# A change to a kernel

A Trainium2 kernel in Tile. Each change is traced through the code before it is run; then its result is given, and at the end why.

## The inputs

From the reference program:

~~~python
D_MODEL = 1024
BATCH = 1
SEQ = 1024
DEPTH = 1
MLA_HEADS = 8
MLA_Q_LORA = 256
MLA_KV_LORA = 128
MLA_NOPE_DIM = 64
MLA_ROPE_DIM = 32
MLA_V_DIM = 64
ROPE_THETA = 10000.0
Q_BLOCK = 128
SC_DIM = 256
SC_WIDTH = 3
SSD_HEADS = 4
SSD_HEAD_DIM = 64
SSD_GROUPS = 2
SSD_STATE = 128
SSD_CONV_WIDTH = 4
SSD_CHUNK = 128
FFN_DIM = 2816
FFN_CONV_WIDTH = 3
NORM_EPS = 1e-6
MLA_QK_DIM = MLA_NOPE_DIM + MLA_ROPE_DIM
MLA_OUT = MLA_HEADS * MLA_V_DIM
SSD_DIM = SSD_HEADS * SSD_HEAD_DIM
SSD_CONV_DIM = SSD_DIM + 2 * SSD_GROUPS * SSD_STATE
SSD_IN = SSD_DIM + SSD_CONV_DIM + SSD_HEADS
IN_WIDTHS = (MLA_Q_LORA, MLA_KV_LORA, MLA_ROPE_DIM, SC_DIM, SC_DIM, SC_DIM, SSD_IN)
IN_SPLITS = tuple(int(v) for v in np.cumsum(IN_WIDTHS)[:-1])
D_IN = sum(IN_WIDTHS)
D_MIX = MLA_OUT + SC_DIM + SSD_DIM
N_HEADS_A = 4
HEAD_DIM_A = 64
W_A = N_HEADS_A * 2 * HEAD_DIM_A
N_HEADS_B = 4
HEAD_DIM_B = D_MODEL // 8
W_B = N_HEADS_B * HEAD_DIM_B
CONV_W = 4
MLSTM_CHUNK = 64
EPS = 1e-6
def setup_inputs(seed=0):
    out = dict(first_inputs(seed))
    for name, value in second_inputs(seed + 1).items():
        if name != "x":
            out[name + "_2"] = value
    return out
def setup_inputs(seed=0):
    import zlib
    import numpy as np
    out = dict(_drawn_inputs(seed))
    spreads = {}
    factors = {'norm_ffn_pre': 2.82,
     'norm_ffn_post': 11.037,
     'mla_q_norm': 8.0,
     'mla_kv_norm': 8.0,
     'ssd_conv_b': 7.781,
     'ssd_dt_bias': 22.368,
     'ssd_norm': 30.112,
     'norm_a_2': 111.666,
     'norm_b_2': 96.828,
     'ssd_a_log': 8.0,
     'ffn_conv_b': 4.972,
     'norm_post_2': 13.955}
    for name, (base, spread) in spreads.items():
        noise = np.random.default_rng([zlib.crc32(name.encode()), seed]).standard_normal(out[name].shape)
        drawn = base * np.exp(spread * noise) if base else spread * noise
        out[name] = __import__('jax').numpy.asarray(drawn.astype(out[name].dtype))
    for name, factor in factors.items():
        out[name] = (out[name] * factor).astype(out[name].dtype)
    return out
~~~

## The kernel

This version passes the check below. Parts that the changes do not touch are left out, as marked.

~~~python
# ... lines 1 to 6 stand in the diff
from concourse import mybir
from concourse.masks import make_identity
from concourse._compat import with_exitstack
F32 = mybir.dt.float32
F32R = mybir.dt.float32r
BF16 = mybir.dt.bfloat16
I32 = mybir.dt.int32
# ... lines 14 to 17 left out
P = 128
S = 1024
D = 1024
# ... lines 21 to 26 left out
def tile_two_blocks(ctx: ExitStack, tc: tile.TileContext, A: dict, out: bass.AP):
# ... lines 28 to 31 left out
    sm = ctx.enter_context(tc.tile_pool(name="small", bufs=6))
    wp = ctx.enter_context(tc.tile_pool(name="wts", bufs=6))
    ap = ctx.enter_context(tc.tile_pool(name="arena", bufs=33))
    dp = ctx.enter_context(tc.tile_pool(name="dram", bufs=1, space=bass.MemoryType.DRAM))
    uid = [0]
    def nm(s):
        uid[0] += 1
        return f"{s}_{uid[0]}"
    def act_tile(shape, s="t", dt=F32):
        return ap.tile(shape, dt, tag="a", name=nm(s))
    def ex_tile(shape, s="ex"):
        return ap.tile(shape, F32, tag="ex", name=nm(s), bufs=4)
    def pt_tile(shape, s="pT", dt=F32):
        return ap.tile(shape, dt, tag="pT", name=nm(s), bufs=5)
    def ss_tile(shape, s="ss"):
        return ap.tile(shape, F32, tag="ssw", name=nm(s), bufs=2)
    def small(n, s="s"):
        return sm.tile([P, n], F32, tag=f"s{n}", name=nm(s))
    def mm(o, l, r, start, stop, onto=False):
        nc.tensor.matmul(o, l, r, start=start, stop=stop, skip_group_check=onto)
    def pipeline(n, stages):
        for i in range(n + max(l for l, _ in stages)):
            for lag, f in stages:
                if 0 <= i - lag < n:
                    f(i - lag)
# ... lines 57 to 74 left out
    def rstd_of(ss, n, inv, s="r"):
        r = small(n, s)
        nc.gpsimd.tensor_scalar(out=r, in0=ss, scalar1=inv, scalar2=EPS, op0=ALU.mult, op1=ALU.add)
        nc.gpsimd.tensor_tensor(out=r, in0=r, in1=nhalf.to_broadcast([P, n]), op=ALU.pow)
        return r
    def bcast(src_row, n, dst, eng=None):
        (eng or nc.gpsimd).dma_start(out=dst, in_=src_row.partition_broadcast(P) if len(src_row.shape) == 1 else src_row.to_broadcast([P, n]))
    def gain_tile(name, mk=None, eng=None):
        g = (mk or act_tile)([P, D], "g")
        bcast(A[name], D, g, eng)
        return g
    def hl_tile(shape, s="w", dt=F32R):
        return wp.tile(shape, dt, tag="hl", name=nm(s))
    def raw_tile(shape, s="raw", dt=F32):
        return wp.tile(shape, dt, tag="raw", name=nm(s), bufs=2)
    def split(raw, hi, lo, eng=nc.vector):
        nc.scalar.copy(hi, raw)
        eng.tensor_tensor(out=lo, in0=raw, in1=hi.bitcast(F32), op=ALU.subtract)
    last_load = [None]
    def wunit(srcs, kt, n, arena=False, mk_raw=None, eng=nc.vector):
        mk = act_tile if arena else hl_tile
        raw = (mk_raw or raw_tile)([P, kt, n])
        o = 0
        for s in srcs:
            w = s.shape[1]
            last_load[0] = nc.sync.dma_start(out=raw[:, :, o:o + w], in_=s.rearrange("(k p) n -> p k n", p=P))
            o += w
        hi, lo = mk([P, kt, n], "whi", F32R), mk([P, kt, n], "wlo", F32R)
        split(raw, hi, lo, eng)
        return hi, lo
    class HT:
        def __init__(self):
            self.t = {}
        def put(self, hf, j):
            if (hf, j) not in self.t:
                self.t[hf, j] = (act_tile([P, 2, 512], "hh", F32R), act_tile([P, 2, 512], "hl", F32R))
            return self.t[hf, j]
        def hi(self, hf, k):
            return self.t[hf, k // 2][0][:, k % 2, :]
        def lo(self, hf, k):
            return self.t[hf, k // 2][1][:, k % 2, :]
    def norm_stages(get, gain, H, mk=None, on_pool=0):
# ... lines 117 to 123 stand in the diff
        def n2(t):
            xt, xn, r = st[t]
            if 2 < t < on_pool:
                nc.scalar.mul(xn, xt, r)
                nc.gpsimd.tensor_tensor(out=xn, in0=xn, in1=gain, op=ALU.mult)
            else:
                nc.vector.scalar_tensor_tensor(out=xn, in0=xt, scalar=r, in1=gain, op0=ALU.mult, op1=ALU.mult)
        def n3(t):
            hf, o = t // 4, (t % 4) * P
            xn = st.pop(t)[1]
            if callable(H):
                return H(t, xn)
            for q in range(2):
                pt = p_tr([P, 4, P])
                for k in range(4):
                    nc.tensor.transpose(out=pt[:, k, :], in_=xn[:, (4 * q + k) * P:(4 * q + k + 1) * P], identity=ident)
                for j in range(2):
                    hi, lo = H.put(hf, 2 * q + j)
                    nc.scalar.copy(hi[:, :, o:o + P], pt[:, 2 * j:2 * j + 2, :])
                    nc.vector.tensor_tensor(out=lo[:, :, o:o + P], in0=pt[:, 2 * j:2 * j + 2, :],
                                            in1=hi[:, :, o:o + P].bitcast(F32), op=ALU.subtract)
        return n1, n2, n3
    tr_tag = ["tp", 2]
    def p_tr(shape=None):
        return ps.tile(shape or [P, 512], F32, tag=tr_tag[0], name=nm("tp"), bufs=tr_tag[1])
    hooks = []
    def halfway():
        if hooks:
            hooks.pop()()
# ... lines 153 to 162 left out
    def tm_mm(o, units, H, t, some=range(8)):
        hf, c = t // 4, (t % 4) * P
        ks = []
        for hi, lo in units:
            for k in range(hi.shape[1]):
# ... lines 168 to 174 left out
    class Pairs:
# ... lines 176 to 178 left out
        def __init__(self, w, cols, B, place, start=((3, 7), (1, 2), (6, 4, 5))):
            self.w, self.cols, self.B, self.place = w, cols, B, place
            self.raw, self.lhs, self.u = {}, {}, {}
            self.made = self.done = self.ready = 0
            self.seq = [(p, n) for ns in start for p in range(2) for n in ns]
            self.seq += [(p, n) for p in range(2, len(cols)) for n in (3, 7, 1, 2, 6, 4, 5)]
            self.hold = len(self.seq)
        def load(self, p):
            self.raw[p] = {}
            for q, c0 in zip((1, 3), self.cols[p]):
                r = act_tile([P, 8, P], "raw")
                nc.sync.dma_start(out=r, in_=self.w[:, c0:c0 + P].rearrange("(k p) n -> p k n", p=P))
                self.raw[p][q], self.raw[p][q + 1] = r[:, 0:4, :], r[:, 4:8, :]
        def sums(self, p, eng):
            r = self.raw[p]
            for n, x, y, op in (("S1", 3, 4, ALU.add), ("S2", "S1", 1, ALU.subtract), ("S4", 2, "S2", ALU.subtract), ("S3", 1, 3, ALU.subtract)):
                r[n] = self.place(p, n) or pt_tile([P, 4, P], n)
# ... lines 196 to 200 left out
        def operand(self, p, n):
            if n in (3, 7, 6, 5) and "S1" not in self.raw[p]:
                self.sums(p, nc.vector)
            x = self.raw[p][{1: 1, 2: 2, 4: 4, 5: "S1", 6: "S2", 7: "S3", 3: "S4"}[n]]
            w = self.lhs[p, n] = hl_tile([P, 2, 4, P], "w")
            nc.scalar.copy(w[:, 0], x)
            nc.vector.tensor_tensor(out=w[:, 1], in0=x, in1=w[:, 0].bitcast(F32), op=ALU.subtract)
            if 0 < p < len(self.cols) - 1:
# ... lines 209 to 218 left out
        def u_tile(self, n="u"):
            self.made += 1
            return (ss_tile if self.made % 3 == 0 else ex_tile)([P, S], n)
        def pieces(self, pt):
# ... lines 223 to 225 left out
            w = self.lhs.pop((p, n))
# ... lines 227 to 232 left out
                    yield
            u = self.u
            m = {2: 3, 3: 3, 7: 7}.get(n)
            if m and (p, m) not in u:
                u[p, m] = self.u_tile()
            if n == 1:
# ... lines 239 to 244 stand in the diff
                nc.scalar.copy(f(1, 0), pt)
            elif n == 2:
# ... lines 247 to 258 stand in the diff
        def step(self, pt):
            for _ in self.pieces(pt):
                pass
            return self.seq[self.done - 1]
        def result(self, p, which):
            return self.u.pop((p, (3, 7)[which]))
        def run(self, ps, done, also={}):
            due = []
            while self.done < len(self.seq):
                p, n = self.step(ps.tile([P, 512], F32, tag="m", name=nm("m")))
                if due:
                    due.pop(0)()
# ... lines 271 to 276 left out
    def tm_weights(w, cols, kc, arena=False):
        units = []
        n = sum(c1 - c0 for c0, c1 in cols)
        k = 0
        while k < 8:
            kk = min(kc, 8 - k)
            units.append(wunit([w[k * P:(k + kk) * P, c0:c1] for c0, c1 in cols], kk, n, arena))
            k += kk
        return units
    sc_bufs = [4]
    def p_sc():
        return ps.tile([P, 512], F32, tag="sc", name=nm("sc"), bufs=sc_bufs[0])
    def soft_scores(st, key, products, n, scale, least=P):
        pts, mx = [], small(2, "mx")
        for b in range(0, n, 512):
            w = min(512, n - b)
            c = max(w, least)
            pt = p_sc()
# ... lines 295 to 301 left out
        nb = small(1, "nb")
# ... lines 303 to 305 left out
    def soft_exp(st, key, ex, scale):
        pts, nb = st[key]
        sums = small(2, "sum")
        for i, (pt, b, w) in enumerate(pts):
            nc.scalar.activation(out=ex[:, b:b + w], in_=pt[:, 0:w], func=AF.Exp, scale=scale, bias=nb, accum_out=sums[:, i:i + 1])
        st[key] = (ex, sums, len(pts))
    def soft_rs(st, key):
# ... lines 313 to 315 left out
        rs = small(1, "rs")
        nc.vector.reciprocal(out=rs, in_=sums[:, 0:1])
        return ex, rs
    c1 = ExitStack()
    cp1 = c1.enter_context(tc.tile_pool(name="const1", bufs=1))
    wd = A["ffn_w_down"][0]
    KH = 11
    TX, TY = [[dp.tile([P, D], F32, name=f"{n}{k}") for k in range(KH)] for n in ("tx", "ty")]
    def down_sums():
        st = {}
        lo, hi = slice(0, 512), slice(512, 1024)
        tt = lambda o, x, y, op: nc.gpsimd.tensor_tensor(out=o, in0=x, in1=y, op=op)
        def load(k):
            st[k] = x, y = ex_tile([P, D], "wx"), ex_tile([P, D], "wy")
            with tc.issue_after(last_load[0].ins):
                nc.sync.dma_start(out=x, in_=wd[k * P:(k + 1) * P, :])
                nc.sync.dma_start(out=y, in_=wd[(KH + k) * P:(KH + k + 1) * P, :])
        def sums(k):
            x, y = st[k]
            tt(y[:, hi], y[:, hi], x[:, hi], ALU.subtract)
            tt(x[:, hi], x[:, hi], x[:, lo], ALU.subtract)
            tt(x[:, lo], y[:, hi], x[:, lo], ALU.add)
            tt(y[:, lo], y[:, lo], x[:, lo], ALU.subtract)
        def store(k):
            for dst, t_ in zip((TX[k], TY[k]), st.pop(k)):
                nc.sync.dma_start(out=dst, in_=t_)
        for i in range(KH + 2):
            for lag, f in ((2, store), (0, load), (1, sums)):
                if 0 <= i - lag < KH:
                    f(i - lag)
            yield
    feat = cp.tile([P, 14 * 8 + 4 * 44], F32, name="feat")
    with tc.tile_pool(name="psA", bufs=3, space=PSUM) as ps:
# ... lines 349 to 363 left out
        H1 = HT()
        xts = {}
        def load_x(t):
            xts[t] = ex_tile([P, D], "x")
            nc.sync.dma_start(out=xts[t], in_=x_in[t * P:(t + 1) * P, :])
        def tmp_tile(shape, s="tmp", dt=F32):
            return hl_tile(shape, s, dt) if s != 'g' else raw_tile(shape)
# ... lines 371 to 373 left out
        g_pre = tmp_tile([P, D], "g")
        bcast(A["norm_mix_pre"], D, g_pre, nc.sync)
        raws = []
        for k in range(4):
            raws.append(act_tile([P, 2, 420], "rawA"))
# ... lines 379 to 383 left out
        bcA = act_tile([P, 1024], "bcA")
# ... lines 385 to 387 left out
        bcast(A["ssd_dt_bias"], 4, bcA[:, 640:644], nc.sync)
        bcast(A["ssd_a_log"], 4, bcA[:, 644:648], nc.sync)
        bcast(A["ssd_d"], 4, bcA[:, 648:652], nc.sync)
        cqT = [(act_tile([P, 2, 512], "cqh", F32R), act_tile([P, 2, 512], "cql", F32R)) for _ in range(2)]
        ckT = (act_tile([P, S], "ckh", F32R), act_tile([P, S], "ckl", F32R))
        dtr = cp1.tile([P, 8, 4], F32, name="dtr")
# ... lines 394 to 400 stand in the diff
        sa = {}
        def a_mm(t):
            pt = ps.tile([P, 1024], F32, tag="p2", name=nm("pA"))
            tm_mm(pt[:, :420], uA, H1, t)
            sa[t] = [pt]
        def a_sq(t):
            pt = sa[t][0]
            cn = pt_tile([P, 384], "cn")
            ss = small(2)
            nc.scalar.activation(out=cn[:, 0:256], in_=pt[:, 0:256], func=AF.Square, accum_out=ss[:, 0:1])
            nc.scalar.activation(out=cn[:, 256:384], in_=pt[:, 256:384], func=AF.Square, accum_out=ss[:, 1:2])
            nc.vector.tensor_scalar(out=ss[:, 1:2], in0=ss[:, 1:2], scalar1=2.0, scalar2=None, op0=ALU.mult)
            r = rstd_of(ss, 2, 1.0 / 256)
            sa[t] += [cn, r]
        def a_nm(t):
# ... lines 416 to 420 left out
            tmp = small(32, "krt")
# ... lines 422 to 428 left out
        def a_tr(t):
            hf, o = t // 4, (t % 4) * P
            pt, cn, r, kr = sa.pop(t)
# ... lines 432 to 444 left out
        def rotary():
# ... lines 446 to 467 left out
            nc.scalar.activation(out=tt, in_=ang, func=AF.Abs)
            nc.vector.tensor_scalar(out=tt, in0=tt, scalar1=-1.0, scalar2=math.pi / 2, op0=ALU.mult, op1=ALU.add)
            nc.scalar.activation(out=c_tm, in_=tt, func=AF.Sin)
        def rotary_q():
            cst = ss_tile([P, 8, P], "cst")
# ... lines 473 to 508 left out
        def split_uA(ks):
            for k in ks:
                uA.append((act_tile([P, 2, 420], "uAh", F32R), act_tile([P, 2, 420], "uAl", F32R)))
                nc.scalar.copy(uA[k][0], raws[k])
                (nc.gpsimd if k % 2 else nc.vector).tensor_tensor(out=uA[k][1], in0=raws[k], in1=uA[k][0].bitcast(F32), op=ALU.subtract)
        zs = [act_tile([P, 4, 256], "zs") for _ in range(2)]
        def z_mm(t):
            pt = ps.tile([P, 1024], F32, tag="p2", name=nm("pz"))
            tm_mm(pt[:, :256], uz, H1, t)
# ... lines 518 to 520 left out
        def ahead(t):
            if t + 4 < NT:
                load_x(t + 4)
            if t == 1:
                uz.extend(tm_weights(w_in, [(1184, 1440)], 4))
# ... lines 526 to 531 left out
        n1(0)
        n2(0)
        split_uA(range(2))
        n3(0)
        split_uA(range(2, 4))
        rotary()
        n1 = skip0(n1)
        n2 = skip0(n2)
        n3 = skip0(n3)
        uz, rot = [], []
        pipeline(NT, [(3, a_nm), (0, n1), (1, n2), (1, n3), (2, a_mm), (1, ahead), (2, a_sq), (3, a_tr), (3, z_mm)])
        mix = {}
        def mix_alloc(j):
            mix[j] = [act_tile([P, 2, 512], "mix") for _ in range(2)]
# ... lines 546 to 550 left out
        def fm_unit(w, c0, H):
            u = ahead_w.pop(c0)
# ... lines 553 to 561 left out
        def p_ss():
            return ps.tile([P, 512], F32, tag=ss_tag[0], name=nm("ss"), bufs=ss_tag[1])
        g = {}
        for n_ in ("dt", "adt", "dfs", "dte", "dec", "tm"):
            g[n_] = cp1.tile([P, 8, 4], F32, name=f"ssd_{n_}")
# ... lines 567 to 601 left out
        def s_a(i):
            c, gi = ssteps[i]
            cs = slice(c * P, (c + 1) * P)
            xsT, BT = xbc[gi], xbc[2 + gi]
            w1 = ss_tile([P, 8, P], "ssw")
            Bt, xdt, xdte, xsD = [w1[:, k, :] for k in range(4)]
            w2 = ss_tile([P, 8, P], "ssw")
            sd[i] = (w1, w2)
            for e in range(2):
                h = 2 * gi + e
                nc.vector.tensor_scalar(out=w2[:, e, :], in0=triU, scalar1=g["adt"][:, c, h:h + 1], scalar2=None, op0=ALU.mult)
# ... lines 613 to 623 left out
        def s_b(i):
# ... lines 625 to 627 left out
            w1, w2 = sd[i]
# ... lines 629 to 635 left out
        def s_c(i):
            w1, w2 = sd[i]
            nc.gpsimd.tensor_tensor(out=w2[:, 4:6, :], in0=w2[:, 2:4, :], in1=w1[:, 4, :].unsqueeze(1).to_broadcast([P, 2, P]), op=ALU.mult)
        def s_d(i):
# ... lines 640 to 642 left out
            w1, w2 = sd[i]
# ... lines 644 to 668 left out
        def s_e(c):
            y = zs[c // 4][:, c % 4, :]
            junk = pt_tile([P, 256], "junk")
            ss = small(1)
# ... lines 673 to 685 left out
        NQ = 8
# ... lines 687 to 693 left out
        def load_kv():
            raw = ex_tile([P, 8, 2, 64], "rawkv")
# ... lines 696 to 703 left out
        def load_q(g):
            raw = raw_tile([P, 2, 4, P])
# ... lines 706 to 792 left out
        for q in range(ns):
            fast = q < NQ
            t0 = 2 * q if fast else 2 * NQ + 4 * (q - NQ)
# ... lines 796 to 808 left out
        cols = [1440 + m * P for m in (0, 2, 4, 1, 3, 5)] + [c0 + i * P for i in range(2) for c0 in (672, 928, 416)]
# ... lines 810 to 812 left out
        for n_, m in enumerate((0, 2, 4)):
# ... lines 814 to 820 left out
        for n_, f in enumerate(dense):
# ... lines 822 to 830 left out
            if n_ in (7, 8):
                load_q(n_ - 7)
                k_tiles(n_ - 7, 0)
    with ExitStack() as ph:
# ... lines 835 to 840 left out
        at = {}
# ... lines 842 to 846 left out
        def a_exp(i, e):
            soft_exp(at, (i, e), ex_tile([P, S]), MLA_SCALE)
# ... lines 849 to 853 left out
        def a_tp(i, e):
            pr, qt = asteps[i]
            ex = at.pop((i, e))[0]
            tl = []
            for b in range(0, qt + 1, 4):
# ... lines 859 to 862 left out
                pT = pt_tile([P, 4, P])
# ... lines 864 to 875 left out
        def a_out(i):
            pr, qt = asteps[i]
            o = (qt % 4) * P
            nc.scalar.copy(mix[pr // 2][qt // 4][:, pr % 2, o:o + P], at.pop(i)[:, 0:P])
        na = len(asteps)
        ss_tag[:] = ["ss", 1]
# ... lines 882 to 914 left out
    x1d = dp.tile([S, D], F32, name="x1d")
    x2d = dp.tile([S, D], F32, name="x2d")
    with ExitStack() as ph:
# ... lines 918 to 920 left out
        def load_out(wname, k0, eng=lambda k: nc.vector):
            return [wunit([A[wname][0][k * P:(k + 1) * P, :]], 1, 1024, arena=k >= k0, mk_raw=act_tile, eng=eng(k)) for k in range(8)]
        def out_proj(mixed, uo, gain, src, dst, extra, order, late=()):
            st = {}
            def o_split(t):
                c = slice((t % 4) * P, (t % 4 + 1) * P)
                sh = [pt_tile([P, 4, P], "sh", F32R) for _ in range(2)]
                sl = act_tile([P, 8, P], "sl", F32R)
# ... lines 929 to 934 left out
            def o_mm(t):
                sh, sl = st[t]
                last = dst is out2 and t == order[-1]
                c2 = [slice(n * 512, (n + 1) * 512) for n in range(2)]
                pt = [p2()] * 2 if not last else [p2() for _ in range(2)]
# ... lines 940 to 945 left out
                st[t] = (c2, pt, last)
            def o_post(t):
                c2, pt, last = st[t]
                xt = ex_tile([P, D], "xr")
                nc.gpsimd.dma_start(out=xt, in_=src[t * P:(t + 1) * P, :])
                o = [ex_tile([P, D], "xo")] * 2 if not last else [ex_tile([P, D], "xo") for _ in range(2)]
                s2 = small(2)
                ss = [small(1) for _ in range(2)] if last else [s2[:, n:n + 1] for n in range(2)]
                for n, c in enumerate(c2):
                    nc.scalar.activation(out=o[n][:, c], in_=pt[n][:, c], func=AF.Square, accum_out=ss[n])
                    nc.vector.tensor_tensor(out=o[n][:, c], in0=pt[n][:, c], in1=gain[:, c], op=ALU.mult)
                nc.gpsimd.tensor_tensor(out=ss[0], in0=ss[0], in1=ss[1], op=ALU.add)
                r = rstd_of(ss[0], 1, 1.0 / D)
                for n, c in enumerate(c2):
                    nc.vector.scalar_tensor_tensor(out=o[n][:, c], in0=o[n][:, c], scalar=r, in1=xt[:, c], op0=ALU.mult, op1=ALU.add)
                    if last:
                        (nc.sync, nc.scalar)[n].dma_start(out=dst[t * P:(t + 1) * P, c], in_=o[n][:, c])
                if not last:
                    nc.gpsimd.dma_start(out=dst[t * P:(t + 1) * P, :], in_=o[0])
                st[t] = o
            pipeline(NT, [(lag, lambda i, f=f: f(order[i])) for lag, f in extra(lambda t: st.pop(t)[0]) + [(0, o_split), (1, o_mm), (1, o_post)] + late])
        uo = load_out("w_out", 3, lambda k: (nc.gpsimd, nc.vector)[k % 2])
        g_post = gain_tile("norm_mix_post", ss_tile)
        g_ffn = gain_tile("norm_ffn_pre", ss_tile)
        HB = {}
        xp = ph.enter_context(tc.tile_pool(name="ffn_x", bufs=1))
        def block_put(key, j):
            if (key, j) not in HB:
                HB[key, j] = (act_tile([P, 2, 512], "hh", F32R), act_tile([P, 2, 512], "hl", F32R))
# ... lines 975 to 980 left out
        def to_blocks(t, xn):
            c = slice((t % 4) * P, (t % 4 + 1) * P)
            pts = []
            for q in range(2):
                pt = p_tr([P, 4, P])
                for k in range(4):
                    nc.tensor.transpose(out=pt[:, k, :], in_=xn[:, (4 * q + k) * P:(4 * q + k + 1) * P], identity=ident)
                pts.append(pt)
            for j in range(2):
                v1, v2 = [pt[:, 2 * j:2 * j + 2, :] for pt in pts]
                if t >= 4:
                    if j not in T1:
                        T1[j] = raw_tile([P, 2, 512])
                    nc.scalar.copy(T1[j][:, :, c], v1)
                    block_split("22", j, v2, c)
                    t3 = pt_tile([P, 2, P], "t3")
# ... lines 997 to 1002 left out
        def to_ffn(get):
            n1, n2, n3 = norm_stages(get, g_ffn, to_blocks)
            return [(2, lead), (3, lead), (3, n2), (3, n3), (2, n1)]
        T2 = []
        def blocks(c):
            f = lambda key, j: [x.bitcast(F32)[:, :, c] for x in HB[key, j]]
            tt = lambda eng, o, x, y, op: eng.tensor_tensor(out=o, in0=x, in1=y, op=op)
            for j in range(2):
                if j == len(T2):
                    T2.append(ex_tile([P, 2, 512], "T2"))
                (h2, l2), t1, t2 = f("22", j), T1[j][:, :, c], T2[j][:, :, c]
                block_split("T1", j, t1, c)
                tt(nc.vector, t2, h2, t1, ALU.subtract)
                tt(nc.vector, t2, t2, l2, ALU.add)
                block_split("T2", j, t2, c)
                h2, l2 = f("21", j)
                tt(nc.gpsimd, t2, h2, t2, ALU.subtract)
                tt(nc.gpsimd, t2, t2, l2, ALU.add)
                block_split("T4", j, t2, c)
        up = Pairs(A["ffn_w_up"][0], [(p * P, 2816 + p * P) for p in range(22)], HB, lambda p, n: xp.tile([P, 4, P], F32, name="S1") if (p, n) == (1, "S1") else None)
        def lead(t):
            if t == 3:
                pt = p2()
                for e in range(2):
                    up.step(pt[:, e * 512:(e + 1) * 512])
        out_proj(mix, uo, g_post, x_in, x1d, to_ffn, (4, 5, 6, 7, 0, 1, 2, 3), [(1, lambda t: up.prime() if t == 3 else None)])
    gd = [dp.tile([P, S], F32, name=f"gd{m}") for m in range(22)]
    w2 = A["w_in_2"][0]
    H3 = HT()
    groups = [(2 * i, min(2, KH - 2 * i)) for i in range(6)]
    A11, A12, A21, A22 = 0, 1, 2, 3
    gq, wb, ready = {}, {}, {}
    def tt(eng, o, x, y, op=ALU.add):
        eng.tensor_tensor(out=o, in0=x, in1=y, op=op)
    SUB = ALU.subtract
    def load_g(key, i):
        hf, kh = divmod(key, 2)
        k0, n = groups[i]
        t_ = pt_tile([P, 1, 512], "g") if n == 1 else act_tile([P, 2, 512], "g") if key != A22 else (ex_tile if i < 4 else ss_tile)([P, 2, 512], "g")
        for e in range(n):
            nc.sync.dma_start(out=t_[:, e, :], in_=gd[kh * KH + k0 + e][:, hf * 512:(hf + 1) * 512])
        gq[key, i] = t_
    def loads(q, i):
# ... lines 1046 to 1052 stand in the diff
            nc.sync.dma_start(out=t_, in_=wd[r:r + m * P, n * 512:(n + 1) * 512].rearrange("(k p) n -> p k n", p=P))
        else:
            src, n = {4: (TY, 0), 5: (TX, 1), 6: (TX, 0), 7: (TY, 1)}[q]
            for e in range(m):
                nc.sync.dma_start(out=t_[:, e, :], in_=src[k0 + e][:, n * 512:(n + 1) * 512])
    def operands(q, i):
        n = groups[i][1]
        l = gq[{1: A11, 5: A21, 6: A21, 4: A22, 7: A22, 2: A12, 3: A12}[q], i]
        other = {5: A22, 6: A11, 7: A21, 3: A21}.get(q)
        if other is not None:
            tt(nc.vector, l, l, gq[other, i], ALU.add if q == 5 else SUB)
        parts = []
        for x, mk in ((l, lambda: act_tile([P, n, 512], "g", F32R)), (wb.pop((q, i)), lambda: hl_tile([P, n, 512]))):
            hi, lo = mk(), mk()
            nc.scalar.copy(hi, x)
            tt(nc.vector, lo, x, hi.bitcast(F32), SUB)
            parts += [hi, lo]
        ready[q, i] = parts
    dorder = [(q, i) for q in (1, 5, 6, 4, 7, 2, 3) for i in range(6)]
    LOAD = 5
    with ExitStack() as ph:
        ps = ph.enter_context(tc.tile_pool(name="psU", bufs=8, space=PSUM, reuse_waits="tile"))
        acc = {}
        def taps(p, which):
            u, m = up.result(p, which), 22 * which + p
            a = acc[p, which] = up.u_tile("acc")
            nc.scalar.activation(out=a, in_=u, func=AF.Identity, scale=f_ffn(2, m), bias=f_ffn(3, m))
            conv_taps(a, u, f_ffn, 3, m)
        def gated(p):
            ag, au = acc.pop((p, 0)), acc.pop((p, 1))
# ... lines 1083 to 1085 left out
        blocks(slice(0, 3 * P))
        blocks(slice(3 * P, 4 * P))
        first = {(21, 2): lambda: [loads(*x) for x in dorder[:3]],
                 (21, 6): lambda: ([loads(*x) for x in dorder[3:LOAD]], operands(*dorder[0])),
                 (21, 4): lambda: operands(*dorder[1])}
        up.run(ps, lambda p: [lambda: taps(p, 1), lambda: taps(p, 0), lambda: None, lambda: gated(p)], first)
    with ExitStack() as ph:
        ps = ph.enter_context(tc.tile_pool(name="psF", bufs=8, space=PSUM, reuse_waits="tile"))
        def p_acc():
            return ps.tile([P, 512], F32, tag="acc", name=nm("acc"))
        yq = {}
        def y_tiles(q):
            ts_ = [act_tile([P, 2, 512], "y") for _ in range(2)]
            yq[q] = [ts_[t // 2][:, t % 2, :] for t in range(4)]
            return yq[q]
        def rows_of(q, t, pt):
            c = lambda n: (yq.get(n) or y_tiles(n))[t]
            add = lambda o, x: tt(nc.vector, o, pt, x)
# ... lines 1104 to 1108 left out
                add(c(6), c(5))
            elif q == 7:
                add(c(4), c(4))
                add(c(5), c(5))
            elif q == 2:
                add(c(1), c(1))
# ... lines 1115 to 1148 stand in the diff
        for n_, (q, i) in enumerate(dorder):
# ... lines 1150 to 1165 stand in the diff
                c = slice(t * P, (t + 1) * P)
                mm(pts[t], lh[:, k, c], rh[:, k, :], (j, k) == (0, 0) and q != 7, False, q == 7)
                mm(pts[t], lh[:, k, c], rl[:, k, :], False, False, q == 7)
                mm(pts[t], ll[:, k, c], rh[:, k, :], False, j == 5, q == 7)
                if by_token and (j, k) == some[-1]:
                    rows_of(q, t, pts[t])
                    finish(t, 0, 1)
            if i == 5:
                for t in range(0 if q == 3 else 4):
# ... lines 1175 to 1185 stand in the diff
    oaT = []
    oad, yad = [[dp.tile([P, S], F32, name=f"{n}{h}") for h in range(4)] for n in ("oad", "yad")]
    vd, od, sod = [[dp.tile([S, 256], F32, name=f"{n}{pr}") for pr in range(2)] for n in ("vd", "od", "sod")]
    qkd = [dp.tile([P, 4, S], F32, name=f"qkd{pr}") for pr in range(2)]
    zbd = [dp.tile([P, 2, S], F32, name=f"zbd{pr}") for pr in range(2)]
    gd2 = {n: [dp.tile([P, S], F32, name=f"{n}{d}") for d in range(8)] for n in ("ga", "gb")}
    c2 = ExitStack()
    cp2 = c2.enter_context(tc.tile_pool(name="const2", bufs=1, reuse_waits="tile"))
    with ExitStack() as ph:
# ... lines 1195 to 1201 left out
        def unit_half(o, w, hf, ks=range(8)):
            hi, lo = w
            for k in ks:
                mm(o, hi[:, k, :], H3.hi(hf, k), k == 0, False)
                mm(o, hi[:, k, :], H3.lo(hf, k), False, False)
                mm(o, lo[:, k, :], H3.hi(hf, k), False, k == 7)
        def fm_job(c0, sink, halves=(0, 1)):
            def run(u):
                for hf in halves:
                    o = p_sc()
# ... lines 1212 to 1216 left out
            return lambda: wunit([w2[:, c0:c0 + P]], 8, P), run
        def tm_job(c0, sink):
            def run(u):
                for t in range(NT):
                    o = p_sc()
                    for k in range(0, 8, 2):
                        tm_mm(o[:, 0:256], u, H3, t, (k, k + 1))
# ... lines 1224 to 1226 left out
            return lambda: tm_weights(w2, [(c0, c0 + 256)], 4), run
        def jobs(js):
            nxt = js[0][0]()
            for i, (_, run) in enumerate(js):
# ... lines 1231 to 1233 left out
                yield from run(cur)
        p_tp()
        bc2 = ss_tile([P, 1024], "bc2")
# ... lines 1237 to 1252 left out
        ROWS = ((slice(0, 64), slice(64, 128), 64), (slice(64, 128), slice(0, 64), 0))
        def dqk_tile(rows):
            t_ = act_tile([P, 2, 512], "dqk", F32R)
            if rows:
                for e, (_, o, _) in enumerate(ROWS):
# ... lines 1258 to 1261 left out
        def k_tiles(hf, i):
            t_ = KH[hf, i] = [dqk_tile(j) for j in range(2)]
            seqi = pt_tile([P, 512], "seqi", I32)
            nc.gpsimd.iota(seqi, pattern=[[1, 512]], base=hf * 512, channel_multiplier=0)
            for e, (_, _, z) in enumerate(ROWS):
# ... lines 1267 to 1348 left out
            def f(hf, o):
                q1, q2 = QH[hf]
                for e, (v, u, z) in enumerate(ROWS):
                    nc.scalar.copy(q1[v, e, :], o[v])
                    nc.vector.tensor_tensor(out=q1[u, e, :], in0=o[v], in1=q1[v, e, :].bitcast(F32), op=ALU.subtract)
                    nc.gpsimd.tensor_copy(q2[v, e, :], q1[v, e, :].bitcast(F32))
                    nc.gpsimd.memset(q2.bitcast(F32)[z:z + 1, e, :], sl8)
                    nc.gpsimd.tensor_scalar(out=q2[z + 32:z + 33, e, :], in0=KH[hf, 0][1].bitcast(F32)[z:z + 1, e, :], scalar1=-sl8, scalar2=1.0, op0=ALU.mult, op1=ALU.mult)
            return f
        def k_sink(h):
            def f(hf, o):
                k1, k2 = KH[hf, h % 2]
                for e, (v, u, _) in enumerate(ROWS):
                    nc.scalar.copy(k1[v, e, :], o[v])
                    nc.vector.tensor_tensor(out=k2[v, e, :], in0=o[v], in1=k1[v, e, :].bitcast(F32), op=ALU.subtract)
                    nc.scalar.copy(k1[u, e, :], o[v])
            return f
        def keep_rows(dst):
            def f(t, o):
                v = act_tile([P, 256], "vo")
                nc.scalar.copy(v, o[:, 0:256])
                nc.sync.dma_start(out=dst[t * P:(t + 1) * P, :], in_=v)
# ... lines 1371 to 1373 left out
        def project_va(j, t):
            n = 264 if j == 0 else 256
            if t // 2 not in VA:
                VA[t // 2] = act_tile([P, 2, 512], "va")
            pt = p_sc()
            tm_mm(pt[:, :n], uv[j], H3, t)
            nc.scalar.copy(VA[t // 2][:, t % 2, j * 256:(j + 1) * 256], pt[:, 0:256])
# ... lines 1381 to 1389 stand in the diff
                o = p_sc()
                unit_half(o, w, hf)
                sink(hf, o)
        q_tiles(1)
        k_tiles(1, 0)
        KH[1, 1] = KH[1, 0]
# ... lines 1396 to 1406 left out
        def d_scores(i, e):
            h, qt = dsteps[i]
            c = slice(qt % 4 * P, (qt % 4 + 1) * P)
            soft_scores(dt_, (i, e), lambda b: [(q[:, e, c], k[:, e, :]) for q, k in zip(QH[qt // 4], KH[b // 512, h % 2])], (qt + 1) * P, 0.125, 256)
        def d_exp(i, e):
            soft_exp(dt_, (i, e), ex_tile([P, S], "dex") if e == 0 else ss_tile([P, S], "dex"), 0.125)
# ... lines 1413 to 1420 left out
        def d_tp(i):
            qt = dsteps[i][1]
            pp = dt_.pop((i, "p"))
            tl = []
            for b in range(0, qt + 1, 4):
# ... lines 1426 to 1429 left out
                pT = pt_tile([P, 4, P])
# ... lines 1431 to 1433 left out
        def d_av(i):
            h, qt = dsteps[i]
            tl = dt_.pop((i, "T"))
# ... lines 1437 to 1440 left out
        def d_sq(i):
            pav = dt_[i, "o"]
            on = sm.tile([P, P], F32, tag="on", name=nm("on"), bufs=2)
            ss = small(1)
            nc.scalar.activation(out=on, in_=pav[:, 0:P], func=AF.Square, accum_out=ss)
            dt_[i, "o"] = (pav, on, rstd_of(ss, 1, 1.0 / P))
# ... lines 1447 to 1450 left out
        def d_out(i):
            h, qt = dsteps[i]
            tp = p_tp()
            nc.tensor.transpose(out=tp[:, 0:P], in_=dt_.pop((i, "o")), identity=ident)
# ... lines 1455 to 1465 left out
        B = {(key, j): H3.t[hf, q + j] for key, hf, q in (("11", 0, 0), ("21", 0, 2), ("22", 1, 2)) for j in range(2)}
        tt = lambda eng, o, x, y, op: eng.tensor_tensor(out=o, in0=x, in1=y, op=op)
        ADD, SUB = ALU.add, ALU.subtract
        def parts(key, j):
            return [x.bitcast(F32) for x in (H3.t[1, j] if key == "12" else B[key, j])]
        def block_of(key, j, x):
            hi, lo = B[key, j] = (act_tile([P, 2, 512], "hh", F32R), act_tile([P, 2, 512], "hl", F32R))
# ... lines 1473 to 1475 left out
        def block_T3():
            for j in range(2):
                (h, l), (h2, l2) = parts("22", j), parts("12", j)
                R.append(raw_tile([P, 2, 512]))
                tt(nc.gpsimd, R[j], h, h2, SUB)
                yield
                tt(nc.gpsimd, R[j], R[j], l, ADD)
                yield
                tt(nc.gpsimd, R[j], R[j], l2, SUB)
                block_of("T3", j, R[j])
                yield
        def block_T2():
            for j in range(2):
                h, l = parts("11", j)
                tt(nc.gpsimd, R[j], R[j], h, ADD)
                yield
                tt(nc.gpsimd, R[j], R[j], l, ADD)
                block_of("T2", j, R[j])
                yield
        def blocks_T14():
            for j in range(2):
                (h, l), t_ = parts("22", j), act_tile([P, 2, 512], "T1")
                tt(nc.vector, t_, h, R[j], SUB)
                tt(nc.vector, t_, t_, l, ADD)
                (h, l) = parts("21", j)
                tt(nc.gpsimd, R[j], h, R[j], SUB)
                tt(nc.gpsimd, R[j], R[j], l, ADD)
# ... lines 1503 to 1506 left out
        def place(p, n):
            if p == 0:
                if not Sp:
                    Sp.extend(hl_tile([P, 2, 4, P], "S", F32) for _ in range(2))
                i = ("S1", "S2", "S3", "S4").index(n)
                return Sp[i // 2][:, i % 2]
            return act_tile([P, 4, P], "S1") if (p, n) == (1, "S1") else None
        zu = Pairs(w2, zcols, B, place, ((1, 2), (3, 7), (6,), (4,), (5,)))
        zu.hold = 2
        def first_products():
            zu.load(1)
            zu.hold = 6
            for _ in range(NP):
                yield from zu.pieces(p_sc())
        tq = itertools.chain(block_T3(), block_T2())
        fill = jobs(heads)
        for i in range(nd + 4):
            if i < nd and i % 8 == 0:
                oaT.append(act_tile([P, S], "oaT"))
                if i == 24:
                    fill = itertools.chain(fill, first_products())
            def adv(j):
                n_ = rate[i // 8] if i < nd else DR
                for _ in range(n_ * (j + 1) // 4 - n_ * j // 4):
# ... lines 1531 to 1564 left out
        for _ in fill:
            pass
        zu.hold = len(zu.seq)
        for _ in tq:
# ... lines 1569 to 1571 left out
    def fetch(br, i, hf):
        if (br, i) not in mw:
            mw[br, i] = wunit([A[("w_a_2", "w_b_2")[br]][0][:, i * 256:(i + 1) * 256]], 4, 256, br == 1 and i > 0)
        if (br, i, hf) not in mgate:
            t_ = mgate[br, i, hf] = act_tile([P, 2, 512], "sg")
# ... lines 1577 to 1579 left out
    def load_ya():
        for hf in range(2):
            for j in range(2):
                t_ = ya[hf, j] = act_tile([P, 2, 512], "ya")
# ... lines 1584 to 1586 left out
        for (hf, j), t_ in ya.items():
            split(t_, *Y[0].put(hf, j))
    ld = {}
    def m_load(pr, c):
        cs = slice(c * P, (c + 1) * P)
        qk = pt_tile([P, 4, P], "qk")
        nc.sync.dma_start(out=qk, in_=qkd[pr][:, :, cs])
        vz = act_tile([P, 2, 385], "vz")
# ... lines 1595 to 1604 left out
    with ExitStack() as ph:
        ps = ph.enter_context(tc.tile_pool(name="psH", bufs=8, space=PSUM, reuse_waits="tile"))
        def act_store(p, which, func, dst):
            def f():
                t_ = zu.result(p, which)
                nc.scalar.activation(out=t_, in_=t_, func=func)
                nc.sync.dma_start(out=dst, in_=t_)
            return f
        def conv_store(p, which, m, dst):
            def f():
                t_ = zu.result(p, which)
                a = zu.u_tile("acc")
                nc.scalar.activation(out=a, in_=t_, func=AF.Identity, scale=f_qk(3, m))
                conv_taps(a, t_, f_qk, 4, m)
                nc.scalar.activation(out=a, in_=a, func=AF.Silu)
                nc.sync.dma_start(out=dst, in_=a)
            return f
        def gate_store(p, which, h):
            def f():
                t_ = zu.result(p, which)
                o = zu.u_tile("oa")
                nc.sync.dma_start(out=o, in_=oad[h])
                nc.scalar.activation(out=t_, in_=t_, func=AF.Silu)
                nc.gpsimd.tensor_tensor(out=t_, in0=t_, in1=o, op=ALU.mult)
                nc.sync.dma_start(out=yad[h], in_=t_)
# ... lines 1630 to 1643 left out
        def out_gate(pr, hf):
            t_, rows = [], slice(hf * 512, (hf + 1) * 512)
# ... lines 1646 to 1649 left out
                nc.scalar.activation(out=t_[0], in_=t_[0], func=AF.Sigmoid)
                nc.sync.dma_start(out=sod[pr][rows, :].rearrange("(t p) d -> p t d", p=P), in_=t_[0])
            return [load, gate]
        zu.run(ps, after, {(len(zcols) - 1, 2): early_loads, (len(zcols) - 1, 6): split_ya})
    with ExitStack() as ph:
        ps = ph.enter_context(tc.tile_pool(name="psG", bufs=2, space=PSUM, reuse_waits="tile"))
# ... lines 1656 to 1661 stand in the diff
                for x in steps[n:n + 2]:
                    fetch(*x)
                u, sg = mw[br, i], mgate.pop((br, i, hf))
                if br == 0:
                    mg[i][hf] = act_tile([P, 2, 512], "mg")
                for e in range(2):
# ... lines 1668 to 1680 left out
        fill = merge([(0, i, hf) for i in range(4) for hf in range(2)] + [(1, i, 0) for i in range(4)], p_sc)
        def adv(n):
            for _ in range(n):
                next(fill, None)
        st = {}
        CS = [C, act_tile([P, 2, 129], "ml_C1")]
        def s0(pr, c):
# ... lines 1688 to 1693 left out
            Dm = st["D", pr, c] = pt_tile([P, 2, P], "Dm")
# ... lines 1695 to 1697 left out
        def s1(pr, c):
            qk, vz = ld[pr, c]
            nc.vector.memset(vz[:, :, 128:129], 1.0)
            ws = ex_tile([P, 1024], "mlw")
# ... lines 1702 to 1708 left out
            nc.vector.scalar_tensor_tensor(out=Sm, in0=pS[:, 0:256].rearrange("p (a b) -> p a b", b=P), scalar=KS,
                                           in1=st.pop(("D", pr, c)), op0=ALU.mult, op1=ALU.mult)
# ... lines 1711 to 1714 left out
        def s2(pr, c):
# ... lines 1716 to 1749 left out
            ss = small(2)
            for e in range(2):
                ue = nd[:, e, 0:128]
                nc.vector.scalar_tensor_tensor(out=ue, in0=ue, scalar=dn[:, e, 0:1], in1=vz[:, e, 129:257], op0=ALU.mult, op1=ALU.mult)
                nc.scalar.activation(out=tin[:, e, 0:128], in_=ue, func=AF.Square, accum_out=ss[:, e:e + 1])
            rr = rstd_of(ss, 2, 1.0 / P)
# ... lines 1756 to 1759 left out
        def s3(pr, c):
            ws, nd = st.pop((pr, c))
            _, vz = ld.pop((pr, c))
# ... lines 1763 to 1769 left out
            cs = slice((c % 4) * P, (c % 4 + 1) * P)
            split(yb, *[x[:, :, cs] for x in Y[1].put(c // 4, pr)])
        nt = len(turns)
        for i in range(nt + 4):
            if 0 < i and i + 1 < nt:
                m_load(*turns[i + 1])
            for (lag, f), n in zip(((0, s0), (4, s3), (1, s1), (2, s2)), RATE):
                if 0 <= i - lag < nt:
                    f(*turns[i - lag])
                adv(n if i < nt else n + (lag in (4, 2)))
        for _ in fill:
            pass
    c2.close()
    with ExitStack() as ph:
# ... lines 1784 to 1788 left out
        for _ in merge([(1, i, 1) for i in range(4)], p_half):
            pass
        out_proj(mg, uo2, g_o2, x2d, out2, lambda get: [], range(NT), [])
# ... lines 1792 to 1798 left out
def kernel(**inputs):
    import concourse.bacc as _bacc
    from concourse.bass_utils import run_bass_kernel_spmd as _run
    nc = _bacc.Bacc("TRN2", target_bir_lowering=False, num_devices=1)
    arrays, args = {}, {}
    for name in _INS:
        a = np.ascontiguousarray(inputs[name])
        arrays[f"in_{name}_dram"] = a
        args[name] = nc.dram_tensor(f"in_{name}_dram", a.shape, mybir.dt.from_np(a.dtype), kind="ExternalInput").ap()
    out = nc.dram_tensor("out_0_dram", (1, S, D), F32, kind="ExternalOutput").ap()
# ... lines 1809 to 1812 left out
~~~

## The check

Each version is built for the chip and then run in the instruction-level simulator with its race detector on. The run must end, and the outputs must be finite and agree with the reference within bounds. A version can fail by a data race, a semaphore race, a deadlock, NaN or inf, wrong values, a read of memory that it has not written, or a refusal by the build. The simulator fills memory that was never written with NaN and refuses most reads of bytes that still belong to an earlier tile. Tile gives a tile its slot at its first write; tiles of one tag take their slots in the order in which the code first writes them, while other ready work may be reordered; a deadlock over slots is found when the kernel is built.

## Change 1, to the kernel above

~~~diff
--- before.py
+++ after.py
@@ -1,6 +1,6 @@
 import itertools
 import math
-from contextlib import ExitStack
+from contextlib import ExitStack, nullcontext
 import numpy as np
 import concourse.bass as bass
 import concourse.tile as tile
@@ -117,7 +117,7 @@
         st = {}
         def n1(t):
             xt = get(t)
-            xn = (mk or ex_tile)([P, D], "xn")
+            xn = mk(t) if mk else ex_tile([P, D], "xn")
             ss = small(1)
             nc.scalar.activation(out=xn, in_=xt, func=AF.Square, accum_out=ss)
             st[t] = (xt, xn, rstd_of(ss, 1, 1.0 / D))
@@ -239,6 +239,7 @@
                 u[p, 1] = raw_tile([P, 512]) if p > 1 or self.seq[0] != (0, 1) else self.u_tile()
             f = lambda q, h: u[p, q][:, h * 512:(h + 1) * 512]
             add = lambda o, x: nc.vector.tensor_tensor(out=o, in0=pt, in1=x, op=ALU.add)
+            last = p == len(self.cols) - 1
             if n in (3, 7):
                 nc.scalar.copy(f(n, 1), pt)
             elif n == 1:
@@ -247,12 +248,12 @@
                 add(f(3, 0), f(1, 0))
             elif n == 6:
                 add(f(1, 0), f(1, 0))
-                nc.gpsimd.tensor_tensor(out=f(7, 1), in0=f(7, 1), in1=f(1, 0), op=ALU.add)
+                (nc.vector if last else nc.gpsimd).tensor_tensor(out=f(7, 1), in0=f(7, 1), in1=f(1, 0), op=ALU.add)
             elif n == 4:
                 add(f(7, 0), f(7, 1))
             else:
                 add(f(1, 0), f(1, 0))
-                add(f(7, 1), f(7, 1))
+                self.tail = add(f(7, 1), f(7, 1))
                 t_ = u.pop((p, 1))
                 nc.gpsimd.tensor_tensor(out=f(3, 1), in0=f(3, 1), in1=t_[:, 0:512], op=ALU.add)
             yield
@@ -394,7 +395,7 @@
         krp = [cp1.tile([P, 64], F32, name=f"krp{i}") for i in range(2)]
         for i in range(2):
             nc.vector.memset(krp[i], 0.0)
-        n1, n2, n3 = norm_stages(lambda t: xts.pop(t), g_pre, H1, ss_tile, 8)
+        n1, n2, n3 = norm_stages(lambda t: xts.pop(t), g_pre, H1, lambda t: ss_tile([P, D], "xn"), 8)
         trig = act_tile([P, 6, 8, 16], "trig")
         ang, rn, tt, c_tm, s_tm, ns_tm = [trig[:, i] for i in range(6)]
         CS = act_tile([P, S], "CS")
@@ -1046,7 +1047,7 @@
         for key in {1: (A11,), 5: (A21, A22), 2: (A12,)}.get(q, ()):
             load_g(key, i)
         k0, m = groups[i]
-        t_ = wb[q, i] = (raw_tile if i % 3 == 2 else lambda shape: act_tile(shape, "raw"))([P, m, 512])
+        t_ = wb[q, i] = {2: raw_tile, 5: lambda shape: pt_tile(shape, "raw")}.get(i, lambda shape: act_tile(shape, "raw"))([P, m, 512])
         if q in (1, 2, 3):
             kh, n = {1: (0, 0), 2: (1, 0), 3: (1, 1)}[q]
             r = (kh * KH + k0) * P
@@ -1115,34 +1116,36 @@
             else:
                 add(c(6), c(6))
         fin = {}
-        def f_1(t, ys, g1):
-            xt = ex_tile([P, D], "xr")
+        def f_x(t):
+            mk = act_tile if t in (2, 3) else ex_tile
+            xt = mk([P, D], "xr")
             nc.sync.dma_start(out=xt, in_=x1d[t * P:(t + 1) * P, :])
-            o = ex_tile([P, D], "xo")
-            ss = small(2)
-            for n in range(2):
-                nc.scalar.activation(out=o[:, n * 512:(n + 1) * 512], in_=ys[n], func=AF.Square, accum_out=ss[:, n:n + 1])
+            fin[t] = (xt, mk([P, D], "xn"), small(2))
+        def f_half(t, n, y):
+            xt, xn, ss = fin[t]
+            c = slice(n * 512, (n + 1) * 512)
+            nc.scalar.activation(out=xn[:, c], in_=y, func=AF.Square, accum_out=ss[:, n:n + 1])
+            tt(nc.vector, y, y, gains[0][:, c], ALU.mult)
+        def f_1(t, ys):
+            for n in range(2 if t >= 4 else 1):
+                f_half(t, 1 - n, ys[1 - n])
+            ss = fin[t][2]
             nc.gpsimd.tensor_tensor(out=ss[:, 0:1], in0=ss[:, 0:1], in1=ss[:, 1:2], op=ALU.add)
-            fin[t] = (xt, o, rstd_of(ss[:, 0:1], 1, 1.0 / D), ys)
-        def f_2(t, g1):
-            xt, o, r, ys = fin[t]
+            fin[t] = (*fin[t], rstd_of(ss[:, 0:1], 1, 1.0 / D), ys)
+        def f_2(t):
+            xt, xn, _, r, ys = fin[t]
             for n in range(2):
                 c = slice(n * 512, (n + 1) * 512)
-                nc.vector.scalar_tensor_tensor(out=o[:, c], in0=ys[n], scalar=r, in1=g1[:, c], op0=ALU.mult, op1=ALU.mult)
-            nc.gpsimd.tensor_tensor(out=o, in0=o, in1=xt, op=ALU.add)
-            fin[t] = o
-        FIN = ((0, lambda t: f_1(t, [yq[4][t - 4], yq[5][t - 4]] if t >= 4 else [yq[1][t], yq[6][t]], gains[0])),
-               (1, lambda t: f_2(t, gains[0])), (2, lambda t: m1(t)), (3, lambda t: m2(t)), (4, lambda t: m3(t)))
+                nc.vector.scalar_tensor_tensor(out=xt[:, c], in0=ys[n], scalar=r, in1=xt[:, c], op0=ALU.mult, op1=ALU.add)
+            nc.scalar.dma_start(out=x2d[t * P:(t + 1) * P, :], in_=xt)
+        FIN = ((0, lambda t: f_1(t, [yq[4][t - 4], yq[5][t - 4]] if t >= 4 else [yq[1][t], yq[6][t]])),
+               (1, f_2), (2, lambda t: norm[0](t)), (3, lambda t: norm[1](t)), (4, lambda t: norm[2](t)))
         gains, norm = [], []
-        m1 = lambda t: norm[0](t)
-        m2 = lambda t: norm[1](t)
-        m3 = lambda t: norm[2](t)
-        def finish(s_, t0, every):
+        def finish(s_, t0, every, lags=(0, 1, 2, 3, 4)):
             for lag, f in FIN[::-1]:
                 t, r = divmod(s_ - lag, every)
-                if r == 0 and 0 <= t < 4:
+                if r == 0 and 0 <= t < 4 and lag in lags:
                     f(t0 + t)
-        p_acc(), p_acc()
         tr_tag[:] = ["acc", 8]
         G = 2
         banks = {}
@@ -1150,16 +1153,26 @@
             if n_ + LOAD < len(dorder):
                 loads(*dorder[n_ + LOAD])
             if n_ + 2 < len(dorder):
-                operands(*dorder[n_ + 2])
+                with tc.issue_after(up.tail.ins) if n_ < 4 else nullcontext():
+                    operands(*dorder[n_ + 2])
             if i == 0:
                 pts = banks[q] = banks.pop(6) if q == 7 else [p_acc() for _ in range(4)]
             by_token = q == 3 and i >= 6 - G
             if q in (2, 3):
-                finish((6 if q == 3 else 0) + i - 1, 4, 2)
+                s_ = (6 if q == 3 else 0) + i
+                if s_ % 2 == 0 and s_ < 8:
+                    f_x(4 + s_ // 2)
+                finish(s_ - 1, 4, 2)
+            if n_ == len(dorder) - 4:
+                uv = [tm_weights(w2, [(1280, 1536)], 4, arena=True)]
             if n_ == len(dorder) - 2:
-                uv = [tm_weights(w2, [(1280, 1536)], 4, arena=True)]; uv.insert(0, tm_weights(w2, [(1024, 1280), (4608, 4616)], 3))
+                uv.insert(0, tm_weights(w2, [(1024, 1280), (4608, 4616)], 3))
             if by_token and i < 5:
                 continue
+            if by_token:
+                for t in range(4):
+                    f_x(t)
+                    f_half(t, 0, yq[1][t])
             some = [(j, k) for j in (range(6 - G, 6) if by_token else (i,)) for k in range(groups[j][1])]
             for t, (j, k) in ([(t, x) for t in range(4) for x in some] if by_token else [(t, x) for x in some for t in range(4)]):
                 lh, ll, rh, rl = ready[q, j]
@@ -1175,11 +1188,7 @@
                     rows_of(q, t, pts[t])
                 if q == 7:
                     gains += [gain_tile("norm_ffn_post", ss_tile), gain_tile("norm_pre_2", ss_tile)]
-                    n1_, n2_, n3_ = norm_stages(lambda t: fin[t], gains[1], H3)
-                    def n1d(t):
-                        n1_(t)
-                        nc.scalar.dma_start(out=x2d[t * P:(t + 1) * P, :], in_=fin[t])
-                    norm += [n1d, n2_, n3_]
+                    norm += norm_stages(lambda t: fin[t][0], gains[1], H3, lambda t: fin[t][1])
         tr_tag[:] = ["tp", 2]
     LAM0 = 0.8 - 0.6 * math.exp(-0.0)
     KS = 128.0 ** -0.5
@@ -1381,9 +1390,11 @@
             if j == 0:
                 nc.vector.tensor_tensor(out=gts[:, t, :], in0=pt[:, 256:264], in1=bc2[:, 256:264], op=ALU.add)
         for i in range(8):
-            if i < 5:
-                finish(4 + i, 0, 1)
             project_va(1 - i // 4, 4 + i % 4)
+            if i < 4:
+                finish(4 + i, 0, 1, (1, 2, 3))
+            if 3 <= i < 7:
+                finish(1 + i, 0, 1, (4,))
         first_units = [wunit([w2[:, c0:c0 + P]], 8, P, True) for c0 in (0, 512)]
         def half_units(hf):
             for w, sink in zip(first_units, (q_sink(0), k_sink(0))):
@@ -1656,6 +1667,7 @@
         pj_bufs[0] = 4
         RATE = (1, 1, 1, 1)
         sc_bufs[0] = 2
+        p_sc()
         mg = [[None] * 2 for _ in range(4)]
         def merge(steps, ps_tile):
             for n, (br, i, hf) in enumerate(steps):
~~~

### Trace

1. The hunks in order.
   - Import of `nullcontext`.
   - `norm_stages`: `mk(t)` now supplies `xn`, and the first caller passes `lambda t: ss_tile([P, D], "xn")`.
   - `Pairs`: the last pair's n=6 add moves from Pool to Vector, and `self.tail` keeps the n=5 add.
   - `loads`: the i=5 weight tile moves from tag `raw` to tag `pT`.
   - `f_x`/`f_half`/`f_1`/`f_2`: x and xn come from `ex` (from `a` for t=2,3), gain is multiplied into y in place, and x2d is stored from `f_2`. Two bare `p_acc()` calls go, and `finish` gains `lags`.
   - Main loop: `issue_after(up.tail.ins)`, `f_x` calls, `uv[1]` loaded at index len-4.
   - `norm` takes x and xn from `fin`.
   - Projection loop: `finish` split by lags. psG: one bare `p_sc()`.

2. `mk` callers. `to_ffn` passes no mk, so `ex_tile([P, D], "xn")` is made as before. The first caller's lambda builds the same ss tile. The third passes `lambda t: fin[t][1]`. All printed callers match.

3. `self.tail = add(f(7, 1), f(7, 1))`: `add` is a lambda returning the Vector instruction, and `.ins` is read as with `last_load[0].ins`. The else branch is reached only by n=5, and (21,5) ends `up.seq`, so the tail exists before the psF loop. Could the edge close a cycle? It constrains Vector work of `operands(dorder[2..5])`, traced later. The tail waits on its PSUM product and on u, neither of which comes from those operands. No cycle. The Vector add for n=6 reads two SBUF tiles from partition 0, a legal form.

4. pT at i=5. `groups[5]` is (10, 1), so the shape is [P,1,512], 2 KiB, the size of the [P,4,P] tiles in that tag. There are 5 slots. Does the extra tile overfill them? A11 lives from (1,5) to operands(6,5). The load of (5,5) adds A21, A22 and its raw: 4 live, since raw(1,5) went at operands(1,5). For (6,5), loaded at n_=12, raw(5,5) was released at n_=9: A11, A21, A22, raw = 4. For (2,5), loaded at n_=30, A22 ended with operands(7,5) at n_=27: A21, A12, raw = 3. Five slots suffice.

5. ex slots in second-half finishing (4 slots). First writes in order: xt4 at s_=0, xn4 at s_=1 (in `f_1`), xt5 at s_=2, xn5 at s_=3, xt6 at s_=4. xt6 needs xt4 released by norm[1](4), at s=3, called at s_=4 just after `f_x(6)`. Can that reader depend on xt6? It needs `f_2(4)` and norm[0](4) plus the gains, all earlier. The DMA only waits. xn6 at s_=5 needs xn4 free: `FIN[::-1]` runs lag 4 (norm[2](4)) before lag 0. xt7 at s_=6 and xn7 at s_=7 repeat the pattern. The last call, s=10 at (3,5), is norm[2](7); only then do `f_x(0)` and `f_x(1)` take ex slots: xt0, xn0, xt1, xn1, exactly 4. Tokens 2 and 3 use the arena.

6. Arena, 33 slots. Around n_=35 (norm[2](4) creates eight H3 tiles): y 8, A12 3, A21 3, raw 2, operand parts 6, H3 8 = 30. At n_=36 two more parts give at most 32. At n_=38: y 4 to 8, parts 6, H3 8, and now uv[1]'s 4, at most 26. At n_=41: y 4, parts 4, H3 8, uv 4, and four for tokens 2 and 3: 24. In the next phase H3's other eight come at i=3, after the y tiles' last read in `f_2(3)` at i=0: about 24 with VA 2 and the two remaining xn. No first write waits on a later one.

7. raw and hl for uv. raw(3,2) is consumed by operands(3,2) at n_=36, before uv[1]'s raws at n_=38. uv[0] needs 6 hl slots at n_=40, while (3,4) and (3,5) still hold 4; the rest free after the by-token products at n_=41, which need only operands already written. It waits but does not lock.

8. Arithmetic. Each half: Square of y into xn with `accum_out` ss[:, n], then y *= gain. Is the square taken after the gain? `f_half` reads y first and Tile orders the in-place write behind it. For t≥4 `f_1` does halves 1 and 0; for t<4 only half 1, with half 0 from the by-token block on yq[1]. Does any product still add into y after the gain? yq[4], yq[5] end at q=7 and are scaled from q=2; yq[1] ends at q=2 and is scaled at (3,5); q=3 adds only `c(6)`, before `finish` for that token. `f_2` gives y·gain·r + x, the old formula. The tuple from `f_1` is (xt, xn, ss, r, ys), and `f_2` unpacks five. norm[0] overwrites xn with squares, norm[1] with the normalised row; the stale squares are not read.

9. Coverage of lags for tokens 0 to 3. `finish(t,0,1)` for t=0..3 runs lag 0 for all, `f_2` 0..2, norm[0] 0..1, norm[1] 0. Then i=0..3 with lags (1,2,3), s=4..7: `f_2(3)`, norm[0](2), norm[0](3), norm[1](1), (2), (3). Lag 4 at i=3..6 has s=4..7: norm[2](0..3). norm[1](3) falls at i=2, norm[2](3) at i=6. Each exactly once and in order. `project_va` in this loop reads tokens 4 to 7, H3 half 1, complete since s=10; `half_units` comes after.

10. Remaining places. `tt` is rebound later with the five arguments `f_half` passes, and `f_half` is not called after psF. gains[0]'s last reader is now `f_half(3,1)` in psF, so bc2's third ss tile finds its slot sooner. s2 smalls: four live at most in 6 slots. Bare `p_acc()` and `p_sc()` write nothing, so by first-write allocation they hold no slot; `p_sc()` follows `sc_bufs[0] = 2`, the count the fill uses. Does Scalar's store of xt race norm[0]? Both only read xt.
   PSUM: at (2,5) four pts plus two transpose tiles, of 8 banks. The rule that each bank is shared by one engine at a time, per the Trainium skill's PSUM page, is kept by Tile's dependencies.

11. Weighing: no printed line yields a fault. The riskiest new access is the in-place scaling of yq[1] before q=3 finishes, closed by `add(c(6), c(6))` being q=3's only update. Next is the ex tag with exactly four slots, closed because the last readers of the tiles holding those slots do not depend on the new tiles. Lines left out around the projection phase remain a small uncertainty. A pass is expected.

Verdict before the run: it passes the check (chance of passing: 84 in 100).

### Result

The version passed the check. It also gave the right result on a Trainium2 chip.

## Why change 1 passed

A near version deadlocked:

~~~text
DeadlockException: Deadlock detected!
Tile bc2_2131_11167 (needed by I-11168, InstDMACopy from kernel.py::81) is waiting for a slot of tag 'ssw' of pool 'arena' (bufs=2); all of that tag's slots are held by g_1997_10474, g_1998_10476.
Tile xr_2116_11029 (needed by I-11030, InstDMACopy from kernel.py::1122) is waiting for a slot of tag 'hl' of pool 'wts' (bufs=6); all of that tag's slots are held by whi_2100_10981, whi_2103_10988, whi_2106_10995, wlo_2101_10982, wlo_2104_10989, wlo_2107_10996.
Tile raw_2208_11931 (needed by I-11932, InstDMACopy from kernel.py::100) is waiting for a slot of tag 'raw' of pool 'wts' (bufs=2); all of that tag's slots are held by raw_2202_11919, raw_2205_11925.
[cut]
~~~

From that version to this one:

~~~diff
--- before.py
+++ after.py
@@ -1118,5 +1118,5 @@
         fin = {}
         def f_x(t):
-            mk = ex_tile if t not in (2, 3) else lambda shape, n: hl_tile(shape, n, F32)
+            mk = act_tile if t in (2, 3) else ex_tile
             xt = mk([P, D], "xr")
             nc.sync.dma_start(out=xt, in_=x1d[t * P:(t + 1) * P, :])
~~~

It holds because x and xn of tokens 2 and 3 do not use tag `hl`: `mk = act_tile if t in (2, 3) else ex_tile`.

Just before, `uv.insert(0, tm_weights(w2, [(1024, 1280), (4608, 4616)], 3))` makes three units of two `hl` tiles, filling all six slots. Those tiles are read by `project_va(0, ...)`, called after the tokens' `f_x` and `f_half` in code order. The near version put the xr of tokens 2 and 3 in `hl`, behind them.

The message names three whi and three wlo tiles, 2100 to 2107, as holders. Counting names from there, two transpose tiles and three names each for tokens 0 and 1 make `xr_2116` token 2's. Without it, token 2 is never normalised. Release of `uv[0]` likely needs `H3` of tokens 2 and 3, through readers in left-out lines, which closes the cycle.

The `bc2` line follows: both ssw slots are held by the `g` tiles, which token 2's `f_half` and norm stages still read. The `raw_2208` wait is likely downstream.

The rule is the check's: a tile takes its slot at first write, in code order per tag. In the arena the same four tiles bring the count to about 24 of 33 slots. The race detector raised nothing, and the chip run gave the right result.

The trace in hindsight. The forecast was right. 

Steps 6 and 7 decided it. Step 7 found that `uv[0]` needs all 6 `hl` slots, which free up after the by-token products. Step 6 placed tokens 2 and 3 in the arena and counted 24 slots; recounted, 4 y, 4 parts, 8 `H3`, 4 `uv` and 4 for the tokens do give 24, and the 30 at n_=35 also holds. Step 5's four `ex` slots for tokens 0 and 1 explain why the other two take another tag to be staged at the same time.

The trace did not ask what another tag would have done. The result settles its doubt about the left-out lines around the projections.

To carry over. When staging tiles are moved to another tag, list which tiles written earlier in code order hold that tag's slots, and check that their last readers do not depend on the new tile.
